# A change to a kernel

A Trainium2 kernel in raw Bass. Each change is traced through the code before it is run; then its result is given, and at the end why.

## The inputs

From the reference program:

~~~python
D_MODEL = 1024
BATCH = 1
SEQ = 128
DEPTH = 1
DEC_BATCH = 1
DEC_SEQ = 512
PAST_LEN = 128
GRID_W = 64
MIX_W = D_MODEL
LRU_W = MIX_W // 2
LRU_BLOCKS = 8
LRU_BS = LRU_W // LRU_BLOCKS
LRU_CONV = 4
LRU_PAD_L = 2
LRU_PAD_R = 1
RGLRU_C = 8.0
GLA_W = MIX_W - LRU_W
GLA_HEADS = 4
GLA_DV = GLA_W // GLA_HEADS
GLA_DK = GLA_DV // 2
GLA_QK = GLA_HEADS * GLA_DK
GLA_RANK = 16
GLA_TAU = 16.0
GLA_CHUNK = 64
N_GROUPS = 4
EXP_PER_GROUP = 4
N_EXPERTS = N_GROUPS * EXP_PER_GROUP
TOP_K_IN_GROUP = 2
D_EXPERT = 256
EPS = 1e-6
IN_SIZES = (LRU_W, LRU_W, GLA_QK, GLA_QK, GLA_W, GLA_W, 2 * GLA_RANK)
IN_SPLITS = tuple(int(s) for s in np.cumsum(IN_SIZES)[:-1])
IN_COLS = int(sum(IN_SIZES))
kernel_name = "hybrid_lru_gla_hmoe_diffusion_step"
~~~

The reference program's inputs, by name, type and shape:

~~~text
x_prompt: float32 [1, 128, 1024]
x_sample: float32 [1, 512, 1024]
state_lru: float32 [1, 1, 2, 512]
state_gla: float32 [1, 1, 2, 4, 64, 128]
c: float32 [1, 1024]
c_ctx: float32 [1024]
ada_w: float32 [1, 1024, 6144]
ada_b: float32 [1, 6144]
norm1_g: float32 [1, 1024]
w_in: float32 [1, 1024, 2592]
conv_w: float32 [1, 4, 512]
conv_b: float32 [1, 512]
lru_wr: float32 [1, 2, 8, 64, 64]
lru_br: float32 [1, 2, 512]
lru_wi: float32 [1, 2, 8, 64, 64]
lru_bi: float32 [1, 2, 512]
lru_lam: float32 [1, 2, 512]
gla_wg: float32 [1, 2, 16, 256]
gla_bg: float32 [1, 2, 256]
gla_norm_g: float32 [1, 128]
w_out: float32 [1, 1024, 1024]
norm2_g: float32 [1, 1024]
router_gw: float32 [1, 1024, 4]
router_gb: float32 [1, 4]
router_ew: float32 [1, 1024, 16]
router_eb: float32 [1, 16]
exp_w13: float32 [1, 16, 1024, 512]
exp_w2: float32 [1, 16, 256, 1024]
final_g: float32 [1024]
~~~

## The kernel

This version passes the check below. Parts that the changes do not touch are left out, as marked.

~~~python
from contextlib import ExitStack
import concourse.bass as bass
from concourse import mybir
F32 = mybir.dt.float32
I32 = mybir.dt.int32
U32 = mybir.dt.uint32
ALU = mybir.AluOpType
ACT = mybir.ActivationFunctionType
AX = mybir.AxisListType
P = 128
EPS = 1e-6
GRID_W = 64
CHUNK = 64
RGLRU_C = 8.0
GLA_TAU = 16.0
def hybrid_step(nc, x_prompt, x_sample, state_lru, state_gla, c, c_ctx, ada_w, ada_b, norm1_g, w_in,
# ... lines 17 to 19 left out
    D = x_sample.shape[2]
# ... lines 21 to 24 left out
    NT = N // P
# ... lines 26 to 36 left out
    NE = router_ew.shape[2]
# ... lines 38 to 52 left out
    with ctx:
        def sb(name, shape, dt=F32):
            return ctx.enter_context(nc.sbuf_tensor(name, shape, dt))
        def sem(name):
            return ctx.enter_context(nc.semaphore(name))
# ... lines 58 to 91 left out
        S = tmp[:, o0:o0 + 4 * NST * DV].rearrange("p (g c v) -> p g c v", g=4, c=NST)
# ... lines 93 to 100 left out
        rows = [[tmp[:, 0:D], tmp[:, D:2 * D], tmp[:, 4 * N:4 * N + D], tmp[:, 4 * N + D:4 * N + 2 * D]],
                [tmp[:, 10 * N:10 * N + D], tmp[:, 10 * N + D:10 * N + 2 * D], qk[:, 0:D], qk[:, D:2 * D]]]
        o0 = 14 * N
        h2 = tmp[:, o0:o0 + 2 * D].rearrange("p (b d) -> p b d", b=2)
# ... lines 105 to 138 left out
        zero = sb("zero", [P, P])
        ident = sb("ident", [P, P])
        ones = sb("ones", [P, P])
        before = sb("before", [P, P])
# ... lines 143 to 168 left out
        r16 = scratch_of(3, NT * NE).rearrange("p a (t e) -> p a t e", t=NT)
        csum = scratch_of(NT, NE)
        tok_sel = scratch_of(2, NT * NE)
        th_scr = csum.rearrange("p a b -> p (a b)")[:, 0:NE * (NT - 1)].rearrange("p (a b) -> p a b", a=NE)
# ... lines 173 to 177 left out
        tok_sum = scratch_of(1, NE)[:, 0, :]
# ... lines 179 to 181 left out
        rt = sb("rt", [P, 8, NT])
        xb = rt[:, :, :].rearrange("p a t -> p (a t)")[:, 0:2 * LC].rearrange("p (c s) -> p c s", c=LC)
# ... lines 184 to 200 left out
        ms = ctx.enter_context(nc.psum_tensor("ms", [P, 2, 512], F32))
# ... lines 202 to 270 left out
        took = {"A": sem("act_took"), "D": sem("dve_took")}
        sums = sem("sums")
        roots = sem("roots")
        act_chain = sem("act_chain")
        dve_chain = sem("dve_chain")
# ... lines 276 to 286 left out
        bready = sem("bready")
        diffs = sem("diffs")
        exps = sem("exps")
        qk_ready = sem("qk_ready")
        kd_ready = sem("kd_ready")
        qin_ready = sem("qin_ready")
        sg_in = sem("sg_in")
        att_ready = sem("att_ready")
        oroot = sem("oroot")
        rowsT = sem("rowsT")
        rows_t_out = sem("rows_t_out")
        rows_out = sem("rows_out")
        rows_in = [sem(f"rows_in{i}") for i in range(2)]
        mx_half = sem("mx_half")
        x1_half = sem("x1_half")
        turned_half = sem("turned_half")
        rows_half = sem("rows_half")
        router_ready = sem("router_ready")
# ... lines 305 to 310 stand in the diff
        xr_in = [sem(f"xr_in{i}") for i in range(3)]
        back_out = [sem(f"back_out{i}") for i in range(3)]
        z_half = sem("z_half")
        z_sum = sem("z_sum")
        z_root = sem("z_root")
        normed = sem("normed")
        rows_done = [sem(f"rows_done{i}") for i in range(2)]
        lfin_ready = sem("lfin_ready")
        lfinT = sem("lfinT")
        lfin_t_out = sem("lfin_t_out")
        outs = sem("outs")
        logits_ready = sem("logits_ready")
        gexp = sem("gexp")
        gready = sem("gready")
        eexp = sem("eexp")
        eready = sem("eready")
        choice = sem("choice")
        ranks = sem("ranks")
        placed = sem("placed")
        tables = sem("tables")
        gates_placed = sem("gates_placed")
        gate_table = sem("gate_table")
        routed = sem("routed")
# ... lines 334 to 384 left out
        def _(sp):
# ... lines 386 to 414 left out
            for wn, src in enumerate((lru_wr, lru_wi)):
                for s in range(2):
                    blocks = src[0, s].rearrange("(c h) a b -> h a c b", h=2)
                    for half in range(2):
                        sp.dma_start(lruw[half * LB:(half + 1) * LB, wn, s, :, half * LB:(half + 1) * LB],
                                     blocks[half]).then_inc(lruw_in, 16)
# ... lines 421 to 447 left out
            def load_row(seq, kind):
                i = 4 * seq + kind
                sp.dma_start(rows[seq][kind], rows_d[i * D:(i + 1) * D].rearrange("(a n) -> a n", a=1).to_broadcast([P, D])) \
# ... lines 451 to 453 left out
                load_row(0, kind)
            for s in range(2):
                for t in range(QT):
                    sp.dma_start(state_gla_new[0, 0, s, 2 * t:2 * t + 2].rearrange("h k v -> (h k) v"), sfin[:, 2 * t + s, :]) \
                        .then_inc(outs, 16)
            wait_taken(sp, f"oT{NT - 1}")
            for kind in range(4):
                load_row(1, kind)
            sp.wait_ge(lfin_t_out, 1)
            sp.dma_start(state_lru_new[0, 0].rearrange("s (c n) -> (s c) n", n=P), lfin_t[:, :]).then_inc(outs, 16)
            def load13(u):
                w = exp_w13[0, order_of[u]].rearrange("(k p) f -> p k f", p=P)
                sp.dma_start(e13[u % 4], w).then_inc(e13_in[u % 4], 16)
            def load2(u):
                w = exp_w2[0, order_of[u]].rearrange("(k p) f -> p k f", p=P)
                sp.dma_start(e2[u % 4], w).then_inc(e2_in[u % 4], 16)
            load13(0)
# ... lines 471 to 477 stand in the diff
            wait_taken(sp, "mx4")
            sp.wait_ge(gx_in[0], 16)
            load2(1)
            load13(2)
            load2(2)
            sp.wait_ge(logits_ready, NT)
            for i in range(2):
# ... lines 485 to 491 stand in the diff
                load13(u)
                sp.wait_ge(y_done, 2 * (u - 3))
                load2(u)
            sp.wait_ge(moe_done, 1)
            n_over = sp.value_load(eidi[0:1, NOV:NOV + 1], min_val=0, max_val=NOV)
            with sp.If(n_over > 0):
                with sp.Fori(0, NOV) as i:
                    with sp.If(n_over > i):
                        e = sp.value_load(eidi[0:1, bass.ds(i, 1)], min_val=0, max_val=NE - 1)
                        sp.dma_start(e13[0], exp_w13[0, bass.ds(e, 1)].rearrange("a (k p) f -> p (a k) f", p=P)).then_inc(ov["w"], 16)
                        sp.dma_start(e2[0], exp_w2[0, bass.ds(e, 1)].rearrange("a (k p) f -> p (a k) f", p=P)).then_inc(ov["w"], 16)
                        sp.wait_ge(ov["out"], (i + 1) * 48)
                        sp.sem_inc(ov_turns, 1)
                    sp.nop()
            sp.wait_ge(outs, 16 * (4 + 1))
        @block.gpsimd
        def _(pool):
            n_chain = [0]
            def link(ins):
                n_chain[0] += 1
                ins.then_inc(pool_chain, 1)
                pool.wait_ge(pool_chain, n_chain[0])
# ... lines 514 to 519 left out
            nc.gpsimd.memset(zero[:, :], 0.0)
            nc.gpsimd.memset(wgb[:, :], 0.0)
            link(nc.gpsimd.memset(ones[:, :], 1.0))
# ... lines 523 to 527 left out
            nc.gpsimd.affine_select(out=before[:, :], in_=ones[:, :], compare_op=ALU.is_gt, fill=0.0, base=0,
                                    pattern=[[1, P]], channel_multiplier=-1)
            nc.gpsimd.affine_select(out=mask[:, 0, :], in_=ones[:, :], compare_op=ALU.is_ge, fill=0.0, base=0,
                                    pattern=[[1, P]], channel_multiplier=-1)
            link(nc.gpsimd.affine_select(out=mask[:, 1, :], in_=ones[:, :], compare_op=ALU.is_ge, fill=0.0, base=0,
# ... lines 533 to 546 left out
            for g in range(4):
                r = 3 * (g % 2)
                last = CHUNK - 1 if g % 2 == 0 else 0
                pool.wait_ge(exps, g + 1)
                nc.gpsimd.tensor_tensor(gt[:, r + 2, :], gt[:, r + 2, :], kk[:, g // 2, :], ALU.mult).then_inc(kd_ready, 1)
                link(nc.gpsimd.tensor_copy(dec[:, g, :], qin[:, g, :].rearrange("p (c i) -> p c i", i=CHUNK)[:, :, last]))
# ... lines 553 to 566 left out
                if u >= 3 + NG:
                    pool.wait_ge(normed, u - 3 - NG + 1)
                pool.indirect_dma_start(xr[:, u % 3, :], None, xacc_d[:, :], rows_at(slot_tok[:, e:e + 1]),
                                        bounds_check=N - 1, oob_is_err=False).then_inc(xr_in[u % 3], 16)
            def put_back(u):
                e = order_of[u]
                pool.wait_ge(z_half, 2 * u + 2)
                pool.indirect_dma_start(xacc_d[:, :], rows_at(back_row[:, e:e + 1]), xr[:, u % 3, :], None,
                                        bounds_check=N - 1, oob_is_err=False).then_inc(back_out[u % 3], 16)
            def give_out(u):
                e = order_of[u]
                pool.wait_ge(normed, u - NG + 1)
                pool.indirect_dma_start(y_sample[0], rows_at(out_row[:, 0, e:e + 1]), ob[:, u % 2, :], None,
                                        bounds_check=NS - 1, oob_is_err=False).then_inc(rows_done[u % 2], 16)
                pool.indirect_dma_start(y_prompt[0], rows_at(out_row[:, 1, e:e + 1]), ob[:, u % 2, :], None,
                                        bounds_check=NP - 1, oob_is_err=False).then_inc(rows_done[u % 2], 16)
            def all_landed():
                for i in range(3):
# ... lines 585 to 593 stand in the diff
            pool.wait_ge(x1_out, 16 * NT)
            gather_residual(0)
            gather_residual(1)
            gather(3)
            for u in range(NE):
                if u + 4 < NE:
                    gather(u + 4)
                if u > NG:
                    give_out(u - 1)
                if u == 0:
                    pool.wait_ge(decoded, 1)
                if u + 1 < NE:
                    put_back(u)
                if u + 2 < NE:
                    gather_residual(u + 2)
            give_out(NE - 1)
            put_back(NE - 1)
            pool.wait_ge(moe_done, 1)
# ... lines 612 to 635 left out
        def _(act):
            A = nc.scalar.activation
            n_chain = [0]
            def chain(ins):
                n_chain[0] += 1
                ins.then_inc(act_chain, 1)
            def settle():
                act.wait_ge(act_chain, n_chain[0])
# ... lines 644 to 664 left out
            A(st[:, 2, :], st[:, 0, :], ACT.Sqrt, bias=eps[:, 0:1], scale=1 / D).then_inc(roots, 1)
            def take_xT(k):
                src = ready(f"xT{k}")
                A(hT[:, k, 0:NS], src[:, 0:NS], ACT.Identity, bias=zero[:, 0:1], scale=A1[:, k, 0:1])
                A(hT[:, k, NS:N], src[:, NS:N], ACT.Identity, bias=zero[:, 0:1], scale=A1[:, k, 1:2]).then_inc(took["A"], 1)
# ... lines 670 to 677 left out
            chain(A(lam[:, 0, :], smT[:, LAM:LAM + 8], ACT.Abs))
            settle()
            A(lam[:, 1, :], lam[:, 0, :], ACT.Exp, scale=-1.0).then_inc(lam_exp, 1)
            chain(A(hb[:, :], smT[:, BR:BR + 16], ACT.Copy, scale=0.5))
# ... lines 682 to 684 left out
            def take_xl(t):
# ... lines 686 to 690 left out
                else:
                    A(grid, src[:, 0:NS].rearrange("p (r w) -> p r w", w=GRID_W), ACT.Identity, bias=xb[:, t, 0:1])
                    A(rest, src[:, NS:N], ACT.Identity, bias=xb[:, t, 1:2]).then_inc(took["A"], 1)
            def bias_xl(t):
                grid, rest = xl_parts(t)
                act.wait_ge(took["A"], count(f"xl{t}")[1])
                A(grid, grid, ACT.Identity, bias=xb[:, t, 0:1])
                A(rest, rest, ACT.Identity, bias=xb[:, t, 1:2]).then_inc(xl_biased, 1)
            def shift_rows():
                act.wait_ge(shift_ready, 1)
                act.wait_ge(product_ready, made["xl3"])
                for k in range(0, KD, 2):
                    A(hT[:, k, 0:NS], hT[:, k, 0:NS], ACT.Identity, bias=mod[:, k, 0:1])
                    i = A(hT[:, k, NS:N], hT[:, k, NS:N], ACT.Identity, bias=mod[:, k, 1:2])
                i.then_inc(hT_ready, 1)
            def take_gates(ch):
                for s in range(2):
                    for w, dst in enumerate((tau, ix)):
                        b = 8 * w + 4 * s + ch
                        A(dst[:, 2 * (ch % 2) + s, :], ready(f"lr{ch}{s}{w}")[:, 0:N], ACT.Tanh, bias=hb[:, b:b + 1], scale=0.5) \
                            .then_inc(took["A"], 1)
            def decays(h):
                act.wait_ge(took["A"], count(f"lr{2 * h + 1}11")[1])
                for j in range(4):
# ... lines 715 to 717 left out
                    A(av[:, j, :], tau[:, j, :], ACT.Exp, bias=lam[:, 3, m:m + 1], scale=lam[:, 3, m:m + 1])
                    chain(A(tau[:, j, :], tau[:, j, :], ACT.Tanh, bias=lam[:, 4, m:m + 1], scale=lam[:, 4, m:m + 1]))
            def input_scales():
                settle()
                for j in range(4):
                    A(tau[:, j, :], tau[:, j, :], ACT.Sqrt, scale=0.25).then_inc(lru_sqrt, 1)
            def take_k(t):
                A(kk[:, t, :], ready(f"k{t}")[:, 0:N], ACT.Copy).then_inc(took["A"], 1)
            def take_q(t):
                A(q[:, t, :], ready(f"q{t}")[:, 0:N], ACT.Copy, scale=DK ** -0.5).then_inc(took["A"], 1)
# ... lines 728 to 731 left out
            def log_decays():
                act.wait_ge(conv_ready, LC)
                for g in range(4):
                    b = BG + 2 * (g % 2) + g // 2
                    A(bcum[:, g, :], ready(f"g{g}")[:, 0:N], ACT.Identity, bias=smT[:, b:b + 1]).then_inc(took["A"], 1)
                for g in range(4):
                    act.wait_ge(took["A"], count(f"g{g}")[1])
                    chain(A(softp[:, g, :], bcum[:, g, :], ACT.Abs))
                settle()
                for g in range(4):
                    chain(A(softp[:, g, :], softp[:, g, :], ACT.Exp, scale=-1.0))
                settle()
                for g in range(4):
                    A(softp[:, g, :], softp[:, g, :], ACT.Ln, bias=1.0).then_inc(zlog, 1)
            def exponentials(g):
                r = 3 * (g % 2)
                act.wait_ge(diffs, g + 1)
                chain(A(gt[:, r + 1, :], gt[:, r, :], ACT.Exp, scale=-1 / GLA_TAU))
                A(qin[:, g, :], bcum[:, g, :], ACT.Exp, scale=1 / GLA_TAU)
                act.wait_ge(act_chain, n_chain[0])
                A(gt[:, r, :], gt[:, r, :], ACT.Exp, scale=1 / GLA_TAU)
                A(gt[:, r + 2, :], gt[:, r + 2, :], ACT.Exp, scale=1 / GLA_TAU).then_inc(exps, 1)
# ... lines 754 to 809 left out
            for h in range(HEADS):
                chain(A(mixT[:, LC + h, :], mixT[:, LC + h, :], ACT.Silu))
            settle()
# ... lines 813 to 818 left out
            for t in range(NT):
# ... lines 820 to 822 left out
                for h in range(HEADS):
                    col = (h % 2) * 512 + (h // 2) * DV
                    chain(A(osq[:, h * DV:(h + 1) * DV], src[:, col:col + DV], ACT.Square, accum_out=orms[:, 0, t, h:h + 1]))
                settle()
                A(orms[:, 1, t, :], orms[:, 0, t, :], ACT.Sqrt, bias=eps[:, 0:1], scale=1 / DV).then_inc(oroot, 1)
            def take_rows(t, half):
                if t >= 2 and half == 0:
                    act.wait_ge(logits_ready, t - 1)
                dst = h2T[:, t % 2, 4 * half:4 * half + 4, :].rearrange("p k n -> p (k n)")
                if half == 0:
                    act.wait_ge(turned_half, t + 1)
                    A(dst, product(f"hh{t}")[:, 0:512], ACT.Copy).then_inc(rows_half, 1)
                else:
                    A(dst, ready(f"hh{t}")[:, 512:D], ACT.Copy).then_inc(took["A"], 1)
            def square(t, half):
                act.wait_ge(x1_half, 2 * t + half + 1)
                cols = slice(512 * half, 512 * half + 512)
                chain(A(gd[:, 0:512], xres[:, t, cols], ACT.Square, accum_out=st[:, 1 + 2 * half, t:t + 1]))
                if half == 0:
                    settle()
                    chain(A(st[:, 0, t:t + 1], st[:, 1, t:t + 1], ACT.Identity, bias=eps[:, 0:1], scale=1 / D))
            for t in range(NT):
                if t:
                    take_rows(t - 1, 0)
                    take_rows(t - 1, 1)
                square(t, 0)
                if t == NT - 1:
                    take_rows(t, 0)
                square(t, 1)
                if t == NT - 1:
# ... lines 853 to 858 stand in the diff
            A(rt[:, 0, :], rt[:, 7, :], ACT.Exp).then_inc(eexp, 1)
            def silu_of(u):
                act.wait_ge(hid, u + 1)
                if u >= 2:
                    act.wait_ge(act_ready, u - 1)
                A(sact[:, u % 2, :], ms[:, u % 2, 0:DE], ACT.Silu).then_inc(silu, 1)
            act.wait_ge(x_turned, 1)
            A(xgT[:, 0, KD // 2:, :].rearrange("p k n -> p (k n)"), ps[:, 0, 512:D], ACT.Copy).then_inc(x_taken, 1)
            silu_of(0)
            def row_roots(u):
                for h in range(2):
                    act.wait_ge(z_half, 2 * u + h + 1)
                    cols = slice(512 * h, 512 * h + 512)
                    A(sq[:, cols], xr[:, u % 3, cols], ACT.Square, accum_out=un[:, h, u:u + 1]).then_inc(z_sum, 1)
                    if h == 0:
                        act.wait_ge(z_sum, 3 * (u - NG) + 1)
                        A(un[:, 2, u:u + 1], un[:, 0, u:u + 1], ACT.Identity, bias=eps[:, 0:1], scale=1 / D).then_inc(z_sum, 1)
                act.wait_ge(z_sum, 3 * (u - NG) + 3)
                A(un[:, 3, u:u + 1], un[:, 1, u:u + 1], ACT.Sqrt, bias=un[:, 2, u:u + 1], scale=1 / D).then_inc(z_root, 1)
# ... lines 878 to 884 left out
            with act.If(n_over > 0):
                with act.Fori(0, NOV) as i:
                    with act.If(n_over > i):
                        act.wait_ge(ov["hid"], i + 1)
                        A(sact[:, 0, :], ms[:, 0, 0:DE], ACT.Silu).then_inc(ov["silu"], 1)
# ... lines 890 to 892 left out
                        A(un[:, 3, 0:1], un[:, 0, 0:1], ACT.Sqrt, bias=eps[:, 0:1], scale=1 / D).then_inc(ov["root"], 1)
# ... lines 894 to 897 left out
        def _(pe):
            mm = nc.tensor.matmul
# ... lines 900 to 904 left out
            def wide(dst, lhsT, rhs, first, last):
                for d, r in zip(halves(dst), halves(rhs)):
                    i = mm(d, lhsT, r, start=first, stop=last)
# ... lines 908 to 910 left out
            nc.tensor.transpose(ms[:, 0, 0:NSM], sm_in[0:NSM, :], ident[0:NSM, 0:NSM])
            nc.tensor.transpose(ms[:, 0, P:P + 6 * KD], adab_in, ident[0:6 * KD, 0:6 * KD]).then_inc(smt_ready, 1)
            def modulation(j):
# ... lines 914 to 920 left out
                for k in range(KD):
                    r = 32 * (k % 4)
                    i = mm(dst[r:r + 32, 0:512], vec[:, k, :], w[:, k, :], start=(k < 4), stop=(k >= 4), skip_group_check=True)
# ... lines 924 to 962 left out
            def values(t):
                dst = start(f"v{t}")
                w = weights("v")
                for k in range(KD):
                    i = mm(dst[:, 0:512], hT[:, k, t * P:(t + 1) * P], w[:, k, :], start=(k == 0), stop=(k == KD - 1))
# ... lines 968 to 988 left out
            for k in range(KD):
                r = 32 * (k % 4)
                for d, x in zip(halves(dst), halves(hT[:, k, :])):
                    i = mm(d[r:r + 2 * RANK, :], wgd[:, k, :], x, start=(k < 4), stop=(k >= 4), skip_group_check=True)
# ... lines 993 to 1023 left out
            for g in range(4):
# ... lines 1025 to 1032 left out
                for hh in range(2):
                    dst = start(f"at{g}{hh}")
                    rows_h = slice(hh * DK, (hh + 1) * DK)
                    for t in range(NT):
                        cols = slice(t * P, (t + 1) * P)
                        i = mm(dst[:, cols], gt[rows_h, r + 1, cols], gt[rows_h, r, cols], start=True, stop=True)
# ... lines 1039 to 1041 left out
                if g == 1:
                    pe.wait_ge(mod_out, 3)
                    nc.tensor.transpose(ms[0:8 * KD, 0, 0:P], A2[:, :, :].rearrange("p a k -> p (a k)"), ident[:, :]).then_inc(rowsT, 1)
                    pe.wait_ge(lfin_ready, 8)
                    nc.tensor.transpose(ms[0:8, 0, P:2 * P], lfin[:, :], ident[:, :]).then_inc(lfinT, 1)
                wait_taken(pe, f"kT{g}")
                for name, chunks in ((f"kvA{g}", range(SC)), (f"kvB{g}", range(SC, NC))):
                    dst = start(name)
                    for cn in chunks:
                        half = slice((cn % 2) * CHUNK, (cn % 2 + 1) * CHUNK)
                        col = (cn % 2) * 512 + (cn - chunks[0]) // 2 * DV
                        t = cn // 2
                        for hh in range(2):
                            h = 2 * tt + hh
                            i = mm(dst[hh * DK:(hh + 1) * DK, col:col + DV],
                                   kdT[g % 2][half, t * P + hh * DK:t * P + (hh + 1) * DK], v[half, t, h * DV:(h + 1) * DV],
# ... lines 1058 to 1066 left out
            def attend(t):
                dst = start(f"o{t}")
                cols = slice(t * P, (t + 1) * P)
                for h in range(HEADS):
# ... lines 1071 to 1073 left out
                    mm(dst[:, out], att[:, h, cols], v[:, t, h * DV:(h + 1) * DV], start=True, stop=False, skip_group_check=True)
# ... lines 1075 to 1081 left out
                    for n, (cn, s, state) in enumerate(parts):
                        r = (cn % 2) * CHUNK
                        i = mm(dst[r:r + CHUNK, out], qin[rows_h, 2 * tt + s, cn * CHUNK:(cn + 1) * CHUNK], state, start=False,
                               stop=(n == len(parts) - 1), skip_group_check=True)
# ... lines 1086 to 1097 left out
                if t:
                    turn_o(t - 1)
            attend(4)
            turn_o(3)
            def turn_rows(t, half):
                pe.wait_ge(x1_half, 2 * t + half + 1)
                dst = start(f"hh{t}")
                for k in range(4 * half, 4 * half + 4):
                    i = nc.tensor.transpose(dst[:, k * P:(k + 1) * P], xres[:, t, k * P:(k + 1) * P], ident[:, :])
                i.then_inc(product_ready if half else turned_half, 1)
            def router(t, half):
                if half:
                    wait_taken(pe, f"hh{t}")
                else:
                    pe.wait_ge(rows_half, t + 1)
                for k in range(4 * half, 4 * half + 4):
                    i = mm(ms[:, 0, t * (NG + NE):(t + 1) * (NG + NE)], h2T[:, t % 2, k, :], rwA[:, 0 if t < ST else 1, k, :],
                           start=(k == 0), stop=(k == KD - 1), skip_group_check=True)
# ... lines 1116 to 1127 stand in the diff
                    i = mm(ms[:, 1, 256:256 + NE], sel_a[:, n, t, :], tok_sel[:, n, t, :], start=(n == 0), stop=(n == 1),
                           skip_group_check=True)
                i.then_inc(tables, 1)
            wait_piece(pe, "wo0")
            wait_piece(pe, "wo1")
            pe.wait_ge(rows_t_out, 1)
            pe.wait_ge(lfin_t_out, 1)
            pe.wait_ge(yl_gated, LC)
            def mix(t, half, ks):
                w = weights(f"wo{half}")
                for k in ks:
                    i = mm(product(f"mx{t}")[:, half * 512:(half + 1) * 512], mixT[:, k, t * P:(t + 1) * P], w[:, k, :],
                           start=(k == 0), stop=(k == KD - 1))
                return i
            for t in range(NT):
                wait_taken(pe, f"oT{t}")
                start(f"mx{t}")
                mix(t, 0, range(0, 4))
# ... lines 1146 to 1151 left out
                if t == 0:
                    pe.wait_ge(shift_terms, 1)
                    mm(ms[:, 1, 0:2 * (NG + NE)], ones[:, :], shifted[:, :, :].rearrange("p s n -> p (s n)"), start=True, stop=True) \
                        .then_inc(shift_sums, 1)
                if t:
                    pe.wait_ge(router_ready, 1)
                    router(t - 1, 0)
                    router(t - 1, 1)
                mix(t, 1, range(0, 6))
                if t:
                    rank(t - 1)
                if t == NT - 1:
                    turn_rows(t, 0)
                mix(t, 1, range(6, KD)).then_inc(product_ready, 1)
                if t == 0:
                    turn_o(NT - 1)
            router(NT - 1, 0)
            table(NT - 2)
            turn_rows(NT - 1, 1)
# ... lines 1171 to 1176 stand in the diff
                i = mm(ms[:, 0, 288:288 + 2 * NE], sel_a[:, n // NT, n % NT, :],
                       gate_sel[:, n // NT, n % NT, :, :].rearrange("p h e -> p (h e)"), start=(n == 0),
                       stop=(n == 2 * NT - 1), skip_group_check=True)
            i.then_inc(gate_table, 1)
            def turn_x(u):
                b = u % 2
                pe.wait_ge(gx_in[u % 3], 16 * (u // 3 + 1))
                if u:
                    pe.wait_ge(x_taken, u)
                for k in range(KD):
                    i = nc.tensor.transpose(ps[:, 0, k * P:(k + 1) * P], gx[:, u % 3, k * P:(k + 1) * P], ident[:, :])
                    if u == 0 and k == KD // 2 - 1:
                        i.then_inc(first_turned, 1)
                i.then_inc(x_turned, 1)
            def hidden(u, ks):
                b = u % 2
                if u == 0:
# ... lines 1194 to 1199 left out
                for k in ks:
                    if u == 0 and k == KD // 2:
                        pe.wait_ge(x_taken, 1)
                    i = mm(ms[:, b, :], xgT[:, b, k, :], e13[u % 4][:, k, :], start=(k == 0), stop=(k == KD - 1))
# ... lines 1204 to 1213 left out
            def output(u):
# ... lines 1215 to 1217 left out
                for half in range(2):
                    if u:
                        pe.wait_ge(y_taken, 2 * u - 1 + half)
                    for k in range(DC):
                        i = mm(ps[:, 2, half * 512:(half + 1) * 512], aT[:, b, k, :], e2[u % 4][:, k, half * 512:(half + 1) * 512],
# ... lines 1223 to 1238 left out
            with pe.If(n_over > 0):
                pe.wait_ge(ov["sel"], 1)
                for n in range(2 * NT):
                    m = mm(ms[:, 1, 0:2 * NOV], ov_sel_a[:, n, :], ov_sel_b[:, n, :], start=(n == 0), stop=(n == 2 * NT - 1))
                m.then_inc(ov["tab"], 1)
                with pe.Fori(0, NOV) as i:
                    with pe.If(n_over > i):
# ... lines 1246 to 1251 left out
                        for k in range(KD):
                            m = mm(ms[:, 0, :], xgT[:, 0, k, :], e13[0][:, k, :], start=(k == 0), stop=(k == KD - 1))
# ... lines 1254 to 1259 left out
                        for half in range(2):
                            for k in range(DC):
                                m = mm(ps[:, 2, half * 512:(half + 1) * 512], aT[:, 0, k, :], e2[0][:, k, half * 512:(half + 1) * 512],
# ... lines 1263 to 1268 left out
        def _(dve):
            V = nc.vector
            tt_, ts_, stt = V.tensor_tensor, V.tensor_scalar, V.scalar_tensor_tensor
            n_chain = [0]
            def chain(ins):
                n_chain[0] += 1
                ins.then_inc(dve_chain, 1)
            def settle():
                dve.wait_ge(dve_chain, n_chain[0])
            def link(ins):
                chain(ins)
                settle()
# ... lines 1281 to 1284 left out
            chain(V.tensor_copy(adab[:, :], ms[:, 0, P:P + 6 * KD]))
            V.tensor_copy(smT[:, :], ms[:, 0, 0:NSM]).then_inc(smt_out, 1)
            dve.wait_ge(roots, 1)
            link(V.reciprocal(st[:, 0, :], st[:, 2, :]))
# ... lines 1289 to 1294 left out
                V.tensor_reduce(dst, src, AX.X, ALU.add).then_inc(took["D"], 1)
            def add_bias(a, b):
                wait_taken(dve, f"aT{b // 4 - 1}")
                for s in range(2):
                    chain(tt_(mod[:, a:b, s], mod[:, a:b, s], adab[:, a:b], ALU.add))
                settle()
            def first_scale(j):
# ... lines 1302 to 1304 left out
                for s in range(2):
                    i = stt(A1[:, a:a + 4, s], mod[:, KD + a:KD + a + 4, s], 1.0, smT[:, N1 + a:N1 + a + 4], ALU.add, ALU.mult)
                    if s == 0:
                        chain(i)
                i.then_inc(mod_out, 1)
                settle()
# ... lines 1311 to 1325 left out
            link(V.reciprocal(lam[:, 3, :], lam[:, 2, :]))
# ... lines 1327 to 1334 left out
            link(stt(lam[:, 5, :], lam[:, 4, :], -2.0, lam[:, 5, :], ALU.mult, ALU.add))
            chain(ts_(lam[:, 3, :], lam[:, 5, :], RGLRU_C / 2, None, ALU.mult))
# ... lines 1337 to 1341 left out
            for s in range(2):
                i = V.tensor_copy(shc[:, :, s], mod[:, 0:KD, s])
                if s == 0:
                    chain(i)
# ... lines 1346 to 1356 left out
            def convolve(ch):
# ... lines 1358 to 1360 left out
                settle()
# ... lines 1362 to 1366 left out
                link(stt(cacc[:, 0:M], xlp[:, ch, 1:M + 1], cw(1), cacc[:, 0:M], ALU.mult, ALU.add))
                link(stt(cacc[:, 0:M], xlp[:, ch, 2:M + 2], cw(2), cacc[:, 0:M], ALU.mult, ALU.add))
                grid = (lambda ap, j: ap[:, j:j + PADS].rearrange("p (r w) -> p r w", w=PAD)[:, :, 0:GRID_W])
                chain(stt(xc[:, ch, 0:NS].rearrange("p (r w) -> p r w", w=GRID_W), grid(xlp[:, ch, :], 3), cw(3), grid(cacc, 0),
                          ALU.mult, ALU.add))
                stt(xc[:, ch, NS:N], xlp[:, ch, PADS + 3:XLP], cw(3), cacc[:, PADS:M], ALU.mult, ALU.add).then_inc(conv_ready, 1)
            def gate_input(ch):
                dve.wait_ge(conv_ready, ch + 1)
                for s in range(2):
                    j = (ch % 2) * 2 + s
                    wait_taken(dve, f"lr{ch}{s}1")
                    chain(stt(ix[:, j, :], ix[:, j, :], 1.0, xc[:, ch, :], ALU.add, ALU.mult))
            def recur(h):
                for ch in (2 * h, 2 * h + 1):
                    for s in range(2):
                        j = (ch % 2) * 2 + s
                        dve.wait_ge(lru_sqrt, 4 * h + j + 1)
                        link(stt(tau[:, j, :], av[:, j, :], 1.0, tau[:, j, :], ALU.add, ALU.mult))
# ... lines 1385 to 1387 left out
                        for part, init in ((slice(0, NS), hcol), (slice(NS, N), 0.0)):
                            xs = ix[:, j, part][:, rev]
                            chain(V.tensor_tensor_scan(tau[:, j, part][:, rev], av[:, j, part][:, rev], xs, init, ALU.mult, ALU.add))
                        settle()
# ... lines 1392 to 1395 left out
                    if ch % 2 == 0:
                        chain(i)
                i.then_inc(lru_done, 1)
            def cumulate():
                for g in range(4):
                    dve.wait_ge(zlog, g + 1)
                    link(stt(bcum[:, g, :], bcum[:, g, :], 0.0, softp[:, g, :], ALU.min, ALU.subtract))
# ... lines 1403 to 1421 left out
            def modulation():
                add_bias(2 * KD, 6 * KD)
                for s in range(2):
                    chain(V.tensor_copy(A2[:, 4 * s + 0, :], mod[:, 2 * KD:3 * KD, s]))
                    chain(stt(A2[:, 4 * s + 1, :], mod[:, 4 * KD:5 * KD, s], 1.0, smT[:, N2:N2 + KD], ALU.add, ALU.mult))
                    chain(V.tensor_copy(A2[:, 4 * s + 2, :], mod[:, 3 * KD:4 * KD, s]))
                    i = V.tensor_copy(A2[:, 4 * s + 3, :], mod[:, 5 * KD:6 * KD, s])
                    if s == 0:
                        chain(i)
# ... lines 1431 to 1433 left out
            def differences(g):
                r = 3 * (g % 2)
                s = g % 2
                mid, last = (CHUNK // 2 - 1, CHUNK - 1) if s == 0 else (CHUNK // 2, 0)
# ... lines 1438 to 1442 left out
                chain(tt_(chunks(gt[:, r, :]), b, b[:, :, mid:mid + 1].to_broadcast([P, NC, CHUNK]), ALU.subtract))
                tt_(chunks(gt[:, r + 2, :]), b[:, :, last:last + 1].to_broadcast([P, NC, CHUNK]), b, ALU.subtract).then_inc(diffs, 1)
# ... lines 1445 to 1462 left out
            def carry(g):
# ... lines 1464 to 1471 left out
                for a, b in zip(seq[:-1], seq[1:]):
                    after = S[:, g, state_slot(s, b), :]
                    i = stt(after, state, dec[:, g, a:a + 1], kv(a, src, 0), ALU.mult, ALU.add)
# ... lines 1475 to 1482 left out
                stt(sfin[:, g, :], after, dec[:, g, b:b + 1], kv(b, src, SC), ALU.mult, ALU.add).then_inc(took["D"], 1)
# ... lines 1484 to 1495 left out
            for g in range(4):
# ... lines 1497 to 1503 left out
                if g == 2:
                    dve.wait_ge(rowsT, 1)
                    dve.wait_ge(lfinT, 1)
                    V.tensor_copy(rows_t[:, :], ms[0:8 * KD, 0, 0:P]).then_inc(rows_t_out, 1)
                    V.tensor_copy(lfin_t[:, :], ms[0:8, 0, P:2 * P]).then_inc(lfin_t_out, 1)
                carry(g)
            def normed_o(t):
                dve.wait_ge(oroot, t + 1)
                link(V.reciprocal(orms[:, 2, t, :], orms[:, 1, t, :]))
# ... lines 1513 to 1517 left out
            def gated_o(t):
                m = mixT[:, LC:, t * P:(t + 1) * P]
                stt(m, ready(f"oT{t}")[:, 0:512].rearrange("p (h n) -> p h n", h=HEADS), smT[:, GN:GN + 1], m,
# ... lines 1521 to 1531 left out
            for s in range(2):
# ... lines 1533 to 1535 left out
                if s == 0:
                    chain(i)
            i.then_inc(shift_terms, 1)
            dve.wait_ge(shift_terms, 1)
            for s in range(2):
                i = tt_(rwA[:, s, :, :].rearrange("p k n -> p n k"), rwn,
                        A2[:, 4 * s + 1:4 * s + 2, :].to_broadcast([P, NG + NE, KD]), ALU.mult)
                if s == 0:
                    chain(i)
            i.then_inc(router_ready, 1)
            def residual(t, half):
                seq = 0 if t < ST else 1
                cols = slice(512 * half, 512 * half + 512)
                if half == 0:
                    dve.wait_ge(rows_in[seq], 16 * 4)
                    dve.wait_ge(mx_half, t + 1)
                    link(tt_(mtmp[:, cols], product(f"mx{t}")[:, cols], rows[seq][0][:, cols], ALU.mult))
                else:
                    tt_(mtmp[:, cols], ready(f"mx{t}")[:, cols], rows[seq][0][:, cols], ALU.mult).then_inc(took["D"], 1)
# ... lines 1555 to 1558 left out
            def scaled_rows(t, half):
                seq = 0 if t < ST else 1
                cols = slice(512 * half, 512 * half + 512)
                if t >= 2 and half == 0:
                    dve.wait_ge(h2_out[t % 2], 16 * (t // 2))
                dve.wait_ge(x1_half, 2 * t + half + 1)
                chain(tt_(h2[:, t % 2, cols], xres[:, t, cols], rows[seq][1][:, cols], ALU.mult))
            def normed_rows(t):
                dve.wait_ge(roots, 2 + t)
                link(V.reciprocal(rt[:, 2, t:t + 1], rt[:, 1, t:t + 1]))
                stt(h2[:, t % 2, :], h2[:, t % 2, :], rt[:, 2, t:t + 1], rows[0 if t < ST else 1][2], ALU.mult, ALU.add).then_inc(h2_ready, 1)
            def by_group(ap):
                return ap.rearrange("p (g e) -> p g e", g=NG)
            def choose(t):
                seq = 0 if t < ST else 1
                dve.wait_ge(logits_ready, t + 1)
                if t == 0:
                    chain(V.memset(lg[:, :, NE + NG:], -3.0e38))
                    chain(V.memset(le8[:, NG:], -3.0e38))
                link(stt(lg[:, t, 0:NE + NG], ms[:, 0, t * (NG + NE):(t + 1) * (NG + NE)], rt[:, 2, t:t + 1], cb[:, seq, :],
                         ALU.mult, ALU.add))
                def largest(n, values):
                    link(V.max(top8[:, n, t, :], values))
                    link(V.max_index(at8[:, n, :], top8[:, n, t, :], values))
                largest(0, lg[:, t, NE:])
                link(tt_(r4[:, 2, t, :], numbers[:, 0:NG], at8[:, 0, 0:1].to_broadcast([P, NG]), ALU.is_equal))
                group = r4[:, 2, t, :].rearrange("p (g a) -> p g a", a=1).to_broadcast([P, NG, EG])
                link(tt_(by_group(oh_scr[:, 0, t, :]), by_group(lg[:, t, 0:NE]), group, ALU.mult))
                link(V.tensor_reduce(le8[:, 0:EG], oh_scr[:, 0, t, :].rearrange("p (g e) -> p e g", g=NG), AX.X, ALU.add))
                largest(1, le8[:, :])
                link(tt_(r4[:, 3:5, t, :], numbers[:, 0:EG].rearrange("p (a e) -> p a e", a=1).to_broadcast([P, 2, EG]),
                         at8[:, 1, 0:2].rearrange("p (i a) -> p i a", a=1).to_broadcast([P, 2, EG]), ALU.is_equal))
                chain(ts_(rt3[:, 0, :].rearrange("p (i t) -> p t i", i=2)[:, t, :], at8[:, 1, 0:2], 0.5 / EG, None, ALU.mult))
                pair = r4[:, 3:5, t, :].rearrange("p i (a e) -> p i a e", a=1).to_broadcast([P, 2, NG, EG])
                link(tt_(r16[:, 0:2, t, :].rearrange("p i (g e) -> p i g e", g=NG), pair,
                         r4[:, 2, t, :].rearrange("p (i g a) -> p i g a", i=1, a=1).to_broadcast([P, 2, NG, EG]), ALU.mult))
                tt_(r16[:, 2, t, :], r16[:, 0, t, :], r16[:, 1, t, :], ALU.add).then_inc(choice, 1)
# ... lines 1596 to 1604 stand in the diff
                rk = ms[:, 1, 128 + t * NE:128 + (t + 1) * NE].rearrange("p (a e) -> p a e", a=1).to_broadcast([P, 2, NE])
                link(tt_(oh_scr[:, :, t, :], r16[:, 0:2, t, :], rk, ALU.mult))
                mine = rank.rearrange("p (i t) -> p t i", i=2)[:, t, :]
                link(V.tensor_reduce(mine, oh_scr[:, :, t, :], AX.X, ALU.add))
                tt_(sel_a[:, :, t, :], numbers[:, :].rearrange("p (a n) -> p a n", a=1).to_broadcast([P, 2, P]),
                    mine.rearrange("p (i a) -> p i a", a=1).to_broadcast([P, 2, P]), ALU.is_equal).then_inc(placed, 1)
            def gather_table(t):
                dve.wait_ge(tables, t + 1)
                if t:
# ... lines 1614 to 1619 stand in the diff
                scaled_rows(t, 0)
                if t >= 2:
                    gather_table(t - 2)
                if t == 0:
                    dve.wait_ge(shift_sums, 1)
                    link(tt_(cb[:, :, :], ms[:, 1, 0:2 * (NG + NE)].rearrange("p (s n) -> p s n", s=2),
                             rbias[:, :].rearrange("p (a e) -> p a e", a=1).to_broadcast([P, 2, NG + NE]), ALU.add))
                if t:
                    choose(t - 1)
# ... lines 1629 to 1636 stand in the diff
            tt_(rt[:, 7, :], top8[:, 1, :, 1], top8[:, 1, :, 0], ALU.subtract).then_inc(eready, 1)
            link(stt(rt3[:, 1, :], rank, float(P), rt3[:, 0, :], ALU.is_ge, ALU.add))
            when = rt3[:, 1, :].rearrange("p (i t) -> p i t", i=2)
            last = rt3[:, 2, :].rearrange("p (i t) -> p i t", i=2)
            link(tt_(last, when, when[:, ::-1, :], ALU.is_gt))
            link(tt_(gate_sel[:, :, :, 1, :], r16[:, 0:2, :, :],
                     last.rearrange("p i (t a) -> p i t a", a=1).to_broadcast([P, 2, NT, NE]), ALU.mult))
            dve.wait_ge(tables, NT)
            stt(slot_tok[:, 0:NE], ms[:, 1, 256:256 + NE], float(N), tok_sum, ALU.add, ALU.add).then_inc(routed, 1)
            dve.wait_ge(gexp, 1)
            dve.wait_ge(eexp, 1)
            link(V.tensor_reduce(rt[:, 5, :], r4[:, 1, :, :], AX.X, ALU.add))
            link(ts_(rt[:, 2, :], rt[:, 0, :], 1.0, None, ALU.add))
            link(tt_(rt[:, 2, :], rt[:, 2, :], rt[:, 5, :], ALU.mult))
            link(V.reciprocal(rt[:, 6, :], rt[:, 2, :]))
            link(tt_(rt[:, 7, :], rt[:, 6, :], rt[:, 0, :], ALU.mult))
            gates_of = rt[:, 6:8, :].rearrange("p i (t a) -> p i t a", a=1).to_broadcast([P, 2, NT, NE])
            tt_(gate_sel[:, :, :, 0, :], r16[:, 0:2, :, :], gates_of, ALU.mult).then_inc(gates_placed, 1)
            oh = r16[:, 0:2, :, :]
            def decode(units, step):
# ... lines 1657 to 1659 left out
                step(stt(out_row[:, 0, units], code, float(FAR - FIN), scr, ALU.add, ALU.add))
                step(ts_(scr, code, float(FIN + NS), -float(FAR), ALU.is_ge, ALU.mult))
                step(stt(out_row[:, 1, units], code, float(FAR - FIN - NS), scr, ALU.add, ALU.add))
# ... lines 1663 to 1674 left out
            link(V.tensor_copy(cnt[:, 0, :], ms[:, 0, 256:256 + NE]))
            chain(V.tensor_copy(slot_gate[:, 0:NE], ms[:, 0, 288:288 + NE]))
            link(stt(coded[:, 0, 0:NE], ms[:, 0, 288 + NE:288 + 2 * NE], float(FIN), slot_tok[:, 0:NE], ALU.mult, ALU.add))
            def count_units(part):
                if part == 0:
                    pick(number, across(numbers[:, 0:NE]))
                    full_units(cnt[:, 1, :], cnt[:, 0, :], ALU.is_gt, NE, th_scr[:, 0:NE, :])
                    link(V.tensor_tensor_scan(cnt[:, 2, :], ones[:, 0:NE], cnt[:, 1, :], 0.0, ALU.mult, ALU.add))
                    link(stt(cnt[:, 3, :], cnt[:, 2, :], float(NE - 1), cnt[:, 1, :], ALU.add, ALU.subtract))
                elif part == 1:
                    pick(base, across(cnt[:, 3, :]))
                    full_units(beyond, rank, ALU.is_ge, 2 * NT, th_scr[:, 0:2 * NT, :])
                    link(stt(pos, beyond, -float(P), rank, ALU.mult, ALU.add))
                    link(tt_(base, base, beyond, ALU.add))
                    link(tt_(base, base, number, ALU.subtract))
                    link(stt(base, beyond, 1.0, base, ALU.min, ALU.mult))
# ... lines 1691 to 1703 left out
            def activate(u):
# ... lines 1705 to 1709 left out
                stt(act_sb[:, b, :], sact[:, b, :], slot_gate[:, e:e + 1], ms[:, b, DE:2 * DE], ALU.mult, ALU.mult).then_inc(act_ready, 1)
# ... lines 1711 to 1719 left out
            link(tt_(rows[1][3], rows[1][3], rows[0][3], ALU.subtract))
            def row_gates(u):
# ... lines 1722 to 1724 left out
                link(stt(g2, rows[1][3], prompt[:, e:e + 1], rows[0][3], ALU.mult, ALU.add))
# ... lines 1726 to 1734 left out
            def norm_rows(u):
                dve.wait_ge(z_root, u - NG + 1)
                link(V.reciprocal(un[:, 4, u:u + 1], un[:, 3, u:u + 1]))
# ... lines 1738 to 1741 left out
                stt(ob[:, u % 2, :], xr[:, u % 3, :], un[:, 4, u:u + 1], fing, ALU.mult, ALU.mult).then_inc(normed, 1)
# ... lines 1743 to 1759 left out
            with dve.If(n_over > 0):
# ... lines 1761 to 1775 left out
                tt_(ov_sel_b[:, :, NOV:2 * NOV], ov_sel_b[:, :, NOV:2 * NOV], each(rt[:, 6:8, :].rearrange("p i t -> p (i t)"), NOV),
# ... lines 1777 to 1784 left out
                step(V.tensor_copy(slot_gate[:, units], ms[:, 1, NOV:2 * NOV]))
                step(ts_(coded[:, 0, units], ms[:, 1, 0:NOV], float(N), None, ALU.add))
# ... lines 1787 to 1791 left out
                with dve.Fori(0, NOV) as i:
                    with dve.If(n_over > i):
# ... lines 1794 to 1800 left out
                        stt(g2, rows[1][3], ov_num[:, 1:2], rows[0][3], ALU.mult, ALU.add).then_inc(ov["g2"], 1)
# ... lines 1802 to 1804 left out
                        stt(act_sb[:, 0, :], sact[:, 0, :], ov_num[:, 0:1], ms[:, 0, DE:2 * DE], ALU.mult, ALU.mult).then_inc(ov["act"], 1)
# ... lines 1806 to 1814 left out
                        V.reciprocal(un[:, 4, 0:1], un[:, 3, 0:1]).then_inc(ov["rec"], 1)
                        dve.wait_ge(ov["rec"], i + 1)
                        stt(ob[:, 0, :], xr[:, 0, :], un[:, 4, 0:1], fing, ALU.mult, ALU.mult).then_inc(ov["fin"], 1)
# ... lines 1818 to 1842 left out
~~~

## The check

Each version is built for the chip and then run in the instruction-level simulator with its race detector on. The run must end, and the outputs must be finite and agree with the reference within bounds. A version can fail by a data race, a semaphore race, a deadlock, NaN or inf, wrong values, a read of memory that it has not written, or a refusal by the build. The simulator fills memory that was never written with NaN and refuses most reads of bytes that still belong to an earlier tile. The race detector takes semaphore waits and drains, with what follows from them, as order. Queue order serves between TensorE's matmuls and transposes, except in the row-tile case below; on another engine it does not order a compute instruction's write after an earlier compute instruction's read, whatever the distance. It also counts as data races, when nothing orders them, two engines on one PSUM bank and 32-partition quadrant, reads included; two matmuls from different row tiles of one tiling mode into one bank and quadrant; and two Pool instructions in which different Q7 cores both read or both write the same 16 partitions, the cores being counted from each operand's start partition. A wait on an engine's compute instruction covers its earlier compute instructions. Most reads of SBUF or PSUM bytes last written under another tensor's name are refused, padding included.

## Change 1, to the kernel above

~~~diff
--- before.py
+++ after.py
@@ -305,6 +305,9 @@
         shift_terms = sem("shift_terms")
         shift_sums = sem("shift_sums")
         h2_ready = sem("h2_ready")
+        last_inverse = sem("last_inverse")
+        last_scaled = sem("last_scaled")
+        summed = sem("summed")
         h2_out = [sem(f"h2_out{i}") for i in range(2)]
         x1_out = sem("x1_out")
         decoded = sem("decoded")
@@ -471,7 +474,7 @@
             load2(0)
             load13(1)
             for t in range(NT):
-                sp.wait_ge(h2_ready, t + 1)
+                sp.wait_ge(h2_ready, t + 1 if t < NT - 1 else NT + 1)
                 sp.dma_start(h2_d[t * P:(t + 1) * P, :], h2[:, t % 2, :]).then_inc(h2_out[t % 2], 16)
                 sp.wait_ge(x1_half, 2 * t + 2)
                 sp.dma_start(xacc_d[t * P:(t + 1) * P, :], xres[:, t, :]).then_inc(x1_out, 16)
@@ -485,7 +488,7 @@
                 sp.wait_ge(h2_out[i], 16 * ((NT - i + 1) // 2))
             load13(3)
             load2(3)
-            sp.wait_ge(h2_ready, NT)
+            sp.wait_ge(h2_ready, NT + 1)
             sp.dma_start(fing, final_g.rearrange("(a n) -> a n", a=1).to_broadcast([P, D])).then_inc(fg_in, 16)
             for u in range(4, NE):
                 sp.wait_ge(hid, u - 3)
@@ -585,9 +588,12 @@
                     pool.wait_ge(back_out[i], 16 * ((NE - i + 2) // 3))
                 for i in range(2):
                     pool.wait_ge(rows_done[i], 32 * (NE - NG) // 2)
-            pool.wait_ge(routed, 1)
+            last = (NT - 1) % 2
+            pool.wait_ge(last_scaled, 1)
+            nc.gpsimd.tensor_tensor(h2[:, last, 512:D], h2[:, last, 512:D], rows[1][2][:, 512:D], ALU.add).then_inc(h2_ready, 1)
             for i in range(2):
                 pool.wait_ge(h2_out[i], 16 * ((NT - i + 1) // 2))
+            pool.wait_ge(routed, 1)
             gather(0)
             gather(1)
             gather(2)
@@ -853,6 +859,9 @@
                     take_rows(t, 1)
                 settle()
                 A(rt[:, 1, t:t + 1], st[:, 3, t:t + 1], ACT.Sqrt, bias=st[:, 0, t:t + 1], scale=1 / D).then_inc(roots, 1)
+            act.wait_ge(last_inverse, 1)
+            last = h2[:, (NT - 1) % 2, 512:D]
+            A(last, last, ACT.Identity, bias=zero[:, 0:1], scale=rt[:, 2, NT - 1:NT]).then_inc(last_scaled, 1)
             act.wait_ge(gready, 1)
             A(r4[:, 1, :, :], r4[:, 0, :, :], ACT.Exp).then_inc(gexp, 1)
             act.wait_ge(eready, 1)
@@ -1116,12 +1125,12 @@
                 if half:
                     i.then_inc(logits_ready, 1)
             def rank(t):
+                dst = ms[:, 1, 128 + t * NE:128 + (t + 1) * NE]
+                if t:
+                    pe.wait_ge(summed, t)
+                    mm(dst, ones[:, :], csum[:, t - 1, :], start=True, stop=False, skip_group_check=True)
                 pe.wait_ge(choice, t + 1)
-                dst = ms[:, 1, 128 + t * NE:128 + (t + 1) * NE]
-                i = mm(dst, before[:, :], r16[:, 2, t, :], start=True, stop=(t == 0), skip_group_check=True)
-                if t:
-                    i = mm(dst, ones[:, :], csum[:, t - 1, :], start=False, stop=True, skip_group_check=True)
-                i.then_inc(ranks, 1)
+                mm(dst, before[:, :], r16[:, 2, t, :], start=(t == 0), stop=True, skip_group_check=True).then_inc(ranks, 1)
             def table(t):
                 pe.wait_ge(placed, t + 1)
                 for n in range(2):
@@ -1171,6 +1180,7 @@
             router(NT - 1, 1)
             rank(NT - 1)
             table(NT - 1)
+            pe.wait_ge(summed, NT)
             pe.wait_ge(gates_placed, 1)
             mm(ms[:, 0, 256:256 + NE], ones[:, :], csum[:, NT - 1, :], start=True, stop=True, skip_group_check=True)
             for n in range(2 * NT):
@@ -1596,9 +1606,10 @@
                 chain(ts_(tok_sel[:, :, t, :], r16[:, 0:2, t, :], tokid[:, t:t + 1], None, ALU.mult))
                 dve.wait_ge(choice, t + 1)
                 if t:
-                    chain(tt_(csum[:, t, :], csum[:, t - 1, :], r16[:, 2, t, :], ALU.add))
+                    dve.wait_ge(summed, t)
+                    tt_(csum[:, t, :], csum[:, t - 1, :], r16[:, 2, t, :], ALU.add).then_inc(summed, 1)
                 else:
-                    chain(V.tensor_copy(csum[:, 0, :], r16[:, 2, 0, :]))
+                    V.tensor_copy(csum[:, 0, :], r16[:, 2, 0, :]).then_inc(summed, 1)
             rank, number, base, beyond, pos, unit = (rt2[:, n, :] for n in range(6))
             def put(t):
                 dve.wait_ge(ranks, t + 1)
@@ -1614,6 +1625,14 @@
                     link(tt_(tok_sum, ms[:, 1, 256:256 + NE], tok_sum, ALU.add))
                 else:
                     link(V.tensor_copy(tok_sum, ms[:, 1, 256:256 + NE]))
+            def half_normed():
+                t = NT - 1
+                settle()
+                dve.wait_ge(roots, 2 + t)
+                V.reciprocal(rt[:, 2, t:t + 1], rt[:, 1, t:t + 1]).then_inc(last_inverse, 1)
+                dve.wait_ge(last_inverse, 1)
+                half = h2[:, t % 2, 0:512]
+                stt(half, half, rt[:, 2, t:t + 1], rows[1][2][:, 0:512], ALU.mult, ALU.add).then_inc(h2_ready, 1)
             dve.wait_ge(consts, 3)
             for t in range(NT):
                 residual(t, 0)
@@ -1629,8 +1648,10 @@
                     put(t - 1)
                 residual(t, 1)
                 scaled_rows(t, 1)
-                normed_rows(t)
+                if t < NT - 1:
+                    normed_rows(t)
             gather_table(NT - 2)
+            half_normed()
             choose(NT - 1)
             put(NT - 1)
             tt_(r4[:, 0, :, :], lg[:, :, NE:NE + NG], top8[:, 0, :, 0:1].to_broadcast([P, NT, NG]), ALU.subtract).then_inc(gready, 1)
~~~

### Trace

1. Hunks in order.
- Three new semaphores: `last_inverse`, `last_scaled`, `summed`.
- SP: the store of the last `h2` tile waits for `h2_ready` at NT+1.
- SP: the `fing` load waits for `h2_ready` at NT+1.
- Pool: new add on `h2[:, last, 512:D]` with `rows[1][2]`, after `last_scaled`, increments `h2_ready`; the `routed` wait moves below the `h2_out` waits.
- ACT: new in-place scale of the same half by `rt[:, 2, NT-1]`, after `last_inverse`, increments `last_scaled`.
- PE `rank`: the two matmuls into `ms` bank 1 swap; the `csum` matmul comes before the `choice` wait, behind `summed`.
- PE: `summed >= NT` before the count matmul into `ms` bank 0.
- DVE `choose`: `csum` writes leave `dve_chain` and increment `summed`.
- DVE: new `half_normed`.
- DVE: `normed_rows(NT-1)` replaced by `half_normed()` after `gather_table(NT - 2)`.

2. Constants. `attend(4)`, `turn_o(3)` and `wait_taken(sp, "mx4")` give NT = 5 (N = 640, four sample tiles and one prompt tile). NE = 16, NG = 4, last slot (NT-1) % 2 = 0. `ms` is [P, 2, 512] fp32, so `ms[:, 1, :]` is one 2 KiB bank holding `shift_sums` (columns 0:40), ranks (128+16t) and the table (256:272).

3. `h2_ready`. DVE increments for t = 0..3 give 1..4; `half_normed` and the Pool add give 5 and 6 in either order. SP waits for 1, 2, 3, 4, 6, 6. Can a late increment fill an early count? The DVE one follows on its own queue. The Pool one needs `last_scaled`, hence `last_inverse`, whose reciprocal follows `settle()` over instructions later than `normed_rows(3)`. Value 5 is the ambiguous one and no printed line waits for it.

4. The last tile of `h2`. `scaled_rows(4, 0)` and `(4, 1)` are `chain`ed; `half_normed` opens with `settle()`, so ACT's read of columns 512:1024 follows them through `last_inverse`. Pool follows ACT through `last_scaled`. DVE touches columns 0:512 only, after `dve.wait_ge(last_inverse, 1)`. `rows[1][2]` was loaded under `rows_in[1]`, awaited in `residual(4, 0)`, which precedes `last_inverse`. All Pool operands are SBUF, fp32, 128 partitions from 0. The arithmetic h·r + shift equals that of `normed_rows`. The previous printed Pool compute instruction is `link`ed; lines 553 to 566 are left out.

5. `rt[:, 2, 4]`. ACT reads it as scale; DVE later overwrites `rt[:, 2, :]` with `ts_(rt[:, 2, :], rt[:, 0, :], 1.0, ...)`. That write follows `dve.wait_ge(gexp, 1)`, and the `gexp` activation is later on ACT than the scale, so the wait covers it. `choose(4)` reads the value after the `last_inverse` wait on DVE.

6. Cycles. Pool: `last_scaled`, add, `h2_out`, `routed`. SP's last store needs the Pool add, which needs only ACT and DVE. `roots >= 6` comes from the Sqrt just before ACT's `last_inverse` wait; it depends on `x1_half` and PE's `turn_rows(4, 1)`, both issued earlier than `half_normed` needs them. `summed >= t` in `rank(t)` comes from `choose(t-1)`, which needs `router(t-1, 1)`, issued earlier on PE. No wait loops back.

7. `csum` values. `summed` counts 1..5 from DVE alone. `rank(t)` reads `csum[t-1]` after `summed >= t`; the count matmul reads `csum[4]` after `summed >= 5`. `choose(t)` reads `csum[t-1]` after `dve.wait_ge(summed, t)`. The later writes to `th_scr`, an alias of `csum`, follow DVE's read of the count matmul's output; the wait for it lies in left-out lines 1663 to 1674.

8. Accumulation in `rank(t)`, t ≥ 1: `start=True` on the `ones` matmul, `start=False` on the `before` matmul, consecutive on PE. The Trainium skill, page "PSUM — Partial Sum Buffer", states that the first flag clears written-bits over the bank but not data. No other matmul lies between the two, so the sum is unchanged. For t = 0 a single matmul has `start=True`.

9. Bank 1 of `ms`: what ordered the first `rank(t)` write against DVE's reads of that bank? Before the change it was `pe.wait_ge(choice, t + 1)`, which covers every DVE instruction before the end of `choose(t)`. Now the first write waits only for `summed >= t` plus whatever PE has already seen. DVE order in trip T: `residual(T,0)`, `scaled_rows(T,0)`, `gather_table(T-2)`, `choose(T-1)`, `put(T-1)`, `residual(T,1)`. PE order in trip T: lines 1146 to 1151 (left out), `router(T-1, 0)`, `router(T-1, 1)`, `mix`, `rank(T-1)`.

10. `rank(1)`, PE trip 2. It writes columns 144:160 after `summed >= 1`, the end of `choose(0)`. `put(0)` reads columns 128:144 after that point. `router(1, 1)` follows `wait_taken(pe, "hh1")`; ACT took `hh1` after `turn_rows(1, 1)` waited `x1_half >= 4`, from `residual(1, 1)`, which DVE issues after `put(0)`. That read is covered. DVE trip 2 then runs `gather_table(0)`, reading columns 256:272 after `tables >= 1`, before `choose(1)`.

11. Is `gather_table(0)` ordered against the `ones` matmul of `rank(1)`? Where `table(0)` is issued is left out, but the printed code bounds it. `choose(1)` comes after `gather_table(0)` on DVE, and the second matmul of `rank(1)` waits `choice >= 2`; the passing code had the same wait, so `table(0)` precedes `rank(1)` on PE. Hence `tables >= 1` does not put the DVE read after the new write. In the other direction, PE's knowledge at that write is `summed >= 1`, and the router waits, which reach DVE's trip 1 only. The only DVE increments between the start of trip 2 and `gather_table(0)` come from `residual(2, 0)`, before the read; `scaled_rows` and `gather_table` use `dve_chain`, which no printed PE line waits for. Later DVE increments (`choice`, `placed`, `took["D"]`) come after `choose(1)`'s end, which the printed PE lines await only after this matmul. Neither access is ordered after the other.

12. The same pair recurs: `rank(2)` against `gather_table(1)`, `rank(3)` against `gather_table(2)`. For the last, `table(3)` is printed before `router(4, 1)` and `rank(4)`; `gather_table(3)` follows `residual(4, 1)`, whose `x1_half >= 10` is the latest DVE point that PE has seen via `turn_rows(4, 1)`; `summed >= 4` is earlier still. So the write to columns 192:208 is unordered with the read of 256:272, here from printed lines alone. Both span 128 partitions of one bank. The same PSUM page states that two engines on one bank and quadrant collide even at disjoint columns, and the check counts this as a data race.

13. Bank 0: the count matmul gains a wait and loses none; `gates_placed` still covers `choose(4)`'s reads.

14. Weighing. Counts, values, operands and cycles close in steps 3 to 8 and 13. The unordered PE write and DVE read on `ms` bank 1 is missing order on every schedule, first met at `rank(1)` against `gather_table(0)` and shown fully at `rank(4)` against `gather_table(3)`. The run is expected to stop on a PSUM bank conflict, a data race.

Verdict before the run: it fails with a data race (chance of passing: 6 in 100).

### Result

The version failed with a data race.

~~~text
PsumBankConflict: PSUM bank conflict (core 0): DVE READ(ms) and the earlier PE WRITE(ms) both use PSUM bank 7, partitions 0-31, and nothing orders them: the earlier instruction is PE instruction #887 and engine DVE is only synchronized with PE instructions through #872.
Prior Instruction I-2401 :  PE Matmult wait:S[summed]>=1 out=[dt.float32@ms_set+656:[[1024, 128], [1, 16]]] in=[dt.float32@tmp_set+14644:[[15623, 128], [1, 16]], dt.float32@ones_set:[[128, 128], [1, 128]]] start_tensor_calc=True stop_tensor_calc=False tile_size=(128, 128) tile_position=(0, 0) 
Current Instruction I-3764 : DVE TensorCopy wait:S[tables]>=1 out=[dt.float32@tmp_set+15424:[[15623, 128], [1, 16]]] in=[dt.float32@ms_set+768:[[1024, 128], [1, 16]]]  update:S[dve_chain]++1
~~~

## Trying a fix

Step 11 found it: PE #887 at `ms_set+656` is the `ones` matmul of `rank(1)`, and the DVE read at `ms_set+768` is `gather_table(0)`. PE needs a wait that `gather_table(t - 1)` satisfies, and this also serves step 12's recurrences.

~~~diff
--- before.py
+++ after.py
@@ -309,4 +309,5 @@
         last_scaled = sem("last_scaled")
         summed = sem("summed")
+        table_read = sem("table_read")
         h2_out = [sem(f"h2_out{i}") for i in range(2)]
         x1_out = sem("x1_out")
@@ -1129,4 +1130,5 @@
                 if t:
                     pe.wait_ge(summed, t)
+                    pe.wait_ge(table_read, t)
                     mm(dst, ones[:, :], csum[:, t - 1, :], start=True, stop=False, skip_group_check=True)
                 pe.wait_ge(choice, t + 1)
@@ -1623,7 +1625,8 @@
                 dve.wait_ge(tables, t + 1)
                 if t:
-                    link(tt_(tok_sum, ms[:, 1, 256:256 + NE], tok_sum, ALU.add))
+                    tt_(tok_sum, ms[:, 1, 256:256 + NE], tok_sum, ALU.add).then_inc(table_read, 1)
                 else:
-                    link(V.tensor_copy(tok_sum, ms[:, 1, 256:256 + NE]))
+                    V.tensor_copy(tok_sum, ms[:, 1, 256:256 + NE]).then_inc(table_read, 1)
+                dve.wait_ge(table_read, t + 1)
             def half_normed():
                 t = NT - 1
~~~

Each `ones` matmul of `rank(t)` now follows the read in `gather_table(t - 1)`, the only unordered DVE access to that bank. That read precedes the end of `choose(t)`, which `rank(t)` awaits anyway, so no cycle is added. DVE waits for each increment before the next, so counts are unambiguous. One more semaphore could exceed the budget, and left-out lines could hide a second fault in the split `h2` work; both seem less likely than a pass. Chance of passing: 85 in 100.

The patched version passed the check.

The run confirms that the three hunks together satisfy the check; it was not run on a chip. The patch cures the fault: each early write now follows the table read. It gives up the overlap with that read, while the `ones` matmul still precedes the `choice` wait. Moving that wait back in front would also do, at the cost of the early start. The forecast's "the end of `choose(t)`, which `rank(t)` awaits anyway" is false: `choice` is raised before the `csum` write.

## Why change 1 failed

The rule comes from the Trainium skill, page "PSUM — Partial Sum Buffer": two engines that access one bank and quadrant at the same time collide, even at different columns. Before the change, the first write of `rank(t)` followed `choice >= t + 1`, raised inside `choose(t)`, which DVE issues after `gather_table(t - 1)`. On a chip an overlap in time would raise `PSUM_COLLISION` and could corrupt the read (not run).

The trace in hindsight. Step 11 decided it, naming the reported pair; the message confirms that `table(0)` precedes `rank(1)`, which was inferred across left-out lines.

Step 9 is false in "covers every DVE instruction before the end of `choose(t)`": `choice` is raised before the `tok_sel` and `csum` writes. Step 11 is false in "come after `choose(1)`'s end" for `choice`, raised inside it. Neither alters the finding.

Step 12's "from printed lines alone" overstates: `start`, `wait_taken` and the `x1_half` increment are left out; step 10 rests on them too. Step 12's later pairs were not reported; the patched version orders all of them. It keeps the lines of steps 3 to 8, so the check accepts those, including step 7's unseen wait.

To carry over. When a matmul is moved ahead of a semaphore wait, list every other engine's access to the same PSUM bank and 32-partition quadrants, whatever its columns, and check which of them that wait had ordered. A narrower wait that covers the matmul's inputs need not cover the bank.
